# A change to a kernel

A Trainium2 kernel in raw Bass. Each change is traced through the code before it is run; then its result is given, and at the end why.

## The inputs

From the reference program:

~~~python
D_MODEL = 2048
BATCH = 1
SEQ = 256
DEPTH = 1
DEC_BATCH = 8
DEC_SEQ = 1
PAST_LEN = 2048
PAGE_SIZE = 128
N_META = 16
GLA_HEADS = 4
GLA_DK = 128
GLA_DV = 256
GLA_RANK = 16
GLA_TAU = 16.0
GLA_CHUNK = 64
SWA_HEADS = 16
SWA_KV_HEADS = 4
SWA_GROUP = SWA_HEADS // SWA_KV_HEADS
SWA_HD = 64
WINDOW = 128
D_FF = 5632
EPS = 1e-6
GLA_QK = GLA_HEADS * GLA_DK
GLA_V = GLA_HEADS * GLA_DV
SWA_Q = SWA_HEADS * SWA_HD
SWA_KV = SWA_KV_HEADS * SWA_HD
SPLITS = (GLA_QK, GLA_QK, GLA_V, GLA_V, GLA_RANK, SWA_Q, SWA_KV, SWA_KV, D_MODEL, D_MODEL)
IN_PROJ = 2 * GLA_QK + 2 * GLA_V + GLA_RANK + SWA_Q + 2 * SWA_KV + 2 * D_MODEL
kernel_name = "hybrid_gla_swa_macaron_meta_step"
F32 = jnp.float32
_drawn_inputs = setup_inputs
def setup_inputs(seed: int = 0) -> dict:
    key = jax.random.key(seed)
    ks = jax.random.split(key, 32)
    WB = min(WINDOW, PAST_LEN)
    def nrm(k, shape, scale):
        return jax.random.normal(k, shape, F32) * scale
    def gain(k, shape):
        return 1.0 + 0.02 * jax.random.normal(k, shape, F32)
    return {
        "x_prompt": nrm(ks[0], (BATCH, SEQ, D_MODEL), 1.0),
        "x_sample": nrm(ks[1], (DEC_BATCH, DEC_SEQ, D_MODEL), 1.0),
        "cache_meta_k": nrm(ks[2], (DEPTH, DEC_BATCH, N_META, SWA_KV_HEADS, SWA_HD), 1.0),
        "cache_meta_v": nrm(ks[3], (DEPTH, DEC_BATCH, N_META, SWA_KV_HEADS, SWA_HD), 1.0),
        "cache_win_k": nrm(ks[4], (DEPTH, DEC_BATCH, WB, SWA_KV_HEADS, SWA_HD), 1.0),
        "cache_win_v": nrm(ks[5], (DEPTH, DEC_BATCH, WB, SWA_KV_HEADS, SWA_HD), 1.0),
        "state_gla": nrm(ks[6], (DEPTH, DEC_BATCH, GLA_HEADS, GLA_DK, GLA_DV), 1.0),
        "meta_tokens": nrm(ks[7], (N_META, D_MODEL), 1.0),
        "ffn1_norm": gain(ks[8], (DEPTH, D_MODEL)),
        "ffn1_w_in": nrm(ks[9], (DEPTH, D_MODEL, 2 * D_FF), D_MODEL ** -0.5),
        "ffn1_w_out": nrm(ks[10], (DEPTH, D_FF, D_MODEL), D_FF ** -0.5),
        "mix_norm": gain(ks[11], (DEPTH, D_MODEL)),
        "w_in": nrm(ks[12], (DEPTH, D_MODEL, IN_PROJ), D_MODEL ** -0.5),
        "gla_a_up": nrm(ks[13], (DEPTH, GLA_RANK, GLA_QK), GLA_RANK ** -0.5),
        "gla_a_bias": nrm(ks[14], (DEPTH, GLA_QK), 0.1),
        "gla_out_norm": gain(ks[15], (DEPTH, GLA_V)),
        "w_gla_o": nrm(ks[16], (DEPTH, GLA_V, D_MODEL), GLA_V ** -0.5),
        "swa_sinks": nrm(ks[17], (DEPTH, SWA_HEADS), 0.5),
        "w_swa_o": nrm(ks[18], (DEPTH, SWA_Q, D_MODEL), SWA_Q ** -0.5),
        "gate_bias": nrm(ks[19], (DEPTH, 2 * D_MODEL), 0.1),
        "w_out": nrm(ks[20], (DEPTH, D_MODEL, D_MODEL), D_MODEL ** -0.5),
        "ffn2_norm": gain(ks[21], (DEPTH, D_MODEL)),
        "ffn2_w_in": nrm(ks[22], (DEPTH, D_MODEL, 2 * D_FF), D_MODEL ** -0.5),
        "ffn2_w_out": nrm(ks[23], (DEPTH, D_FF, D_MODEL), D_FF ** -0.5),
        "final_norm": gain(ks[24], (D_MODEL,)),
    }
def setup_inputs(seed=0):
    import zlib
    import numpy as np
    out = dict(_drawn_inputs(seed))
    spreads = {}
    factors = {'ffn1_norm': 4.987,
     'gla_out_norm': 59.653,
     'swa_sinks': 64.0,
     'gate_bias': 4.288,
     'ffn2_norm': 21.479,
     'final_norm': 22.479,
     'cache_meta_k': 5.456,
     'cache_meta_v': 4.177,
     'w_swa_o': 3.311}
    for name, (base, spread) in spreads.items():
        noise = np.random.default_rng([zlib.crc32(name.encode()), seed]).standard_normal(out[name].shape)
        drawn = base * np.exp(spread * noise) if base else spread * noise
        out[name] = __import__('jax').numpy.asarray(drawn.astype(out[name].dtype))
    for name, factor in factors.items():
        out[name] = (out[name] * factor).astype(out[name].dtype)
    return out
~~~

## The kernel

This version passes the check below. Parts that the changes do not touch are left out, as marked.

~~~python
from contextlib import ExitStack
import numpy as np
import concourse.bass as bass
from concourse import mybir
ALU = mybir.AluOpType
ACT = mybir.ActivationFunctionType
AX = mybir.AxisListType
F32 = mybir.dt.float32
F32R = mybir.dt.float32r
P = 128
D = 2048
DFF = 5632
KD = D // P
# ... lines 14 to 16 left out
NP_, NS, NM = 256, 8, 16
TR = NP_ + NS
TA = TR + NM
M0 = TR
GH, DK, DV, RANK = 4, 128, 256, 16
TAU = 16.0
CK = 16
NCK = NP_ // CK
NH, HD, WIN = 16, 64, 128
# ... lines 26 to 30 left out
GLA_IN = SWA_IN + 6
GATE_A = GLA_IN + 8
GLA_R = GATE_A + 8
GATE_B = GLA_R + 4
# ... lines 35 to 39 left out
GQ, GK, GV, SQ, SK, SV, KDUP = 0, 4, 8, 16, 24, 26, 28
def build_layer(nc, t):
    ctx = ExitStack()
    with ctx:
# ... lines 44 to 58 left out
        proj = sb("proj", [P, 32, TA])
        rstd = sb("rstd", [P, TA])
        gadT = sb("gadT", [P, TA])
        y3_hi = y_hi[:].rearrange("p (k t) -> p k t", k=KD)
        y3_lo = y_lo[:].rearrange("p (k t) -> p k t", k=KD)
# ... lines 64 to 80 left out
        R = sb("scratch", [P, 6848])
# ... lines 82 to 115 left out
        S = at(3232, GH, DV)
        Pd = at(4256, CK, GH, CK)
        k_tok = at(5280, 512, parts=CK)
        gv_tok = at(5792, 1024, parts=CK)
        a_smp = at(6816, GH, NS)
        kd, edl, eb, qd = (hT[:, GH * i:GH * i + GH, M0:TA] for i in range(4))
        vbuf, dl, attT = proj[:, 16:24, M0:TA], proj[:, 24:28, M0:TA], proj[0:CK, 28:32, M0:TA]
        S0 = R[:, 3136:3136 + 3 * GH * DV].rearrange("p (n h v) -> p n h v", n=3, h=GH)
# ... lines 124 to 127 left out
        r_act, r_sg = a_up[:, 0:TR], gadT[:, 0:TR]
        siga = proj[:, 16:32, 0:TR]
        merged = proj[:, 0:16, 0:TR]
        bank = [ctx.enter_context(nc.psum_tensor(f"bank{i}", [P, 512], F32)) for i in range(8)]
        raw_loaded = [sem("raw_loaded0"), sem("raw_loaded1")]
        hi_split, lo_split = sem("hi_split"), sem("lo_split")
        slab_done, bank_free = sem("slab_done"), sem("bank_free")
# ... lines 135 to 163 left out
        rhi_done, rlo_done, r_sum = sem("rhi_done"), sem("rlo_done"), sem("r_sum")
        n_pick, n_vbc, n_decay, n_state, n_o, n_oT = (
            sem(n) for n in ("n_pick", "n_vbc", "n_decay", "n_state", "n_o", "n_oT"))
        r_sig, siga_done = sem("r_sig"), sem("siga_done")
        r_done = sem("r_done")
# ... lines 169 to 177 left out
        def chunk_cols(c):
            return slice(M0, TA) if c is None else (
                slice(c * CK, (c + 1) * CK) if isinstance(c, int) else bass.ds(c * CK, CK))
        def later(u, n=1):
            return not isinstance(u, int) or u > n
        def key_decay(act, u):
            act.wait_ge(g_dl, u + 1)
            act.activation(edl, dl, ACT.Exp, scale=1.0 / TAU).then_inc(g_edl, 1)
# ... lines 186 to 188 left out
        def start_decay(act, cols, u):
            if later(u, 0):
                act.wait_ge(g_S, 4 * u)
            if later(u):
                act.wait_ge(g_qd, u - 1)
            act.activation(eb, bc[:, :, cols], ACT.Exp, scale=1.0 / TAU).then_inc(g_eb, 1)
        def to_tokens(act, u):
            act.wait_ge(g_vt, u + 1)
            if later(u, 0):
                act.wait_ge(g_kv, u)
            if later(u):
                act.wait_ge(g_o, u - 1)
            act.activation(gv_tok[:, 0:512], bank[4][0:CK, :], ACT.Copy).then_inc(g_vtok, 1)
            act.activation(gv_tok[:, 512:], bank[5][0:CK, :], ACT.Copy).then_inc(g_vtok, 1)
            act.wait_ge(g_kt, u + 1)
            act.activation(k_tok, bank[3][0:CK, :], ACT.Copy).then_inc(g_ktok, 1)
        def out_tile(act, c):
            act.wait_ge(g_o, c + 1)
            act.activation(oT[:, :, chunk_cols(c)], bank[2][:, P:2 * P].rearrange("p (a b) -> p a b", a=8),
                           ACT.Copy).then_inc(g_oT, 1)
# ... lines 209 to 212 left out
        def decay_to_end(dve, c, u):
            if later(u, 0):
                dve.wait_ge(g_kd, u)
            dve.tensor_tensor(dl, bc[:, :, end_col(c)].broadcast_to([P, GH, CK]), bc[:, :, chunk_cols(c)],
                              ALU.subtract).then_inc(g_dl, 1)
        def decayed_keys(dve, c, u):
            if later(u, 0):
                dve.wait_ge(g_kt, u)
            dve.wait_ge(g_edl, u + 1)
            dve.tensor_tensor(kd, proj[:, GK:GK + 4, chunk_cols(c)], edl, ALU.mult).then_inc(g_kd, 1)
# ... lines 223 to 226 left out
        def pair_diffs(dve, c, u):
# ... lines 228 to 230 left out
            dve.tensor_tensor(Pd, by_t(b), by_s(b), ALU.subtract).then_inc(g_diff, 1)
            dve.wait_ge(g_diff, 2 * u - 1)
            dve.tensor_scalar(Pd, Pd, 0.0, None, ALU.min).then_inc(g_diff, 1)
        def pair_products(dve, c, u):
            cols = chunk_cols(c)
            dve.wait_ge(g_exp, u)
            dve.tensor_tensor(Pd, Pd, by_s(proj[:, GK:GK + 4, cols]), ALU.mult).then_inc(g_pk, 1)
            dve.wait_ge(g_pk, u)
            dve.tensor_tensor(Pd, Pd, by_t(proj[:, GQ:GQ + 4, cols]), ALU.mult).then_inc(g_P, 1)
        def attention(dve, u):
            dve.wait_ge(g_att, u)
            dve.tensor_tensor(attT, bank[2][0:CK, 0:GH * CK].rearrange("p (h t) -> p h t", h=GH), causal[:],
                              ALU.mult).then_inc(g_attT, 1)
        def new_state(dve, u):
            dve.wait_ge(g_kv, u + 1)
            if later(u, 0):
                dve.wait_ge(g_o, u)
                dve.wait_ge(g_S, 4 * u)
                dve.wait_ge(g_eb, u + 1)
            for h in range(GH):
                kv = bank[6 + h // 2][:, (h % 2) * DV:(h % 2 + 1) * DV]
                if later(u, 0):
                    dve.scalar_tensor_tensor(S[:, h], S[:, h], eb[:, h, CK - 1:CK], kv, ALU.mult, ALU.add).then_inc(g_S, 1)
                else:
                    dve.tensor_copy(S[:, h], kv).then_inc(g_S, 1)
        def turn(pe, u):
            pe.wait_ge(g_vbuf, u + 1)
            if later(u, 0):
                pe.wait_ge(g_vtok, 2 * u)
            for j in range(8):
                last = pe.transpose(bank[4 + j // 4][0:CK, (j % 4) * P:(j % 4 + 1) * P], vbuf[:, j], ident[:])
            last.then_inc(g_vt, 1)
            pe.wait_ge(g_kd, u + 1)
            if later(u, 0):
                pe.wait_ge(g_ktok, u)
            for h in range(GH):
                last = pe.transpose(bank[3][0:CK, h * DK:(h + 1) * DK], kd[:, h], ident[:])
            last.then_inc(g_kt, 1)
        def attend(pe, u):
            pe.wait_ge(g_P, u)
            if later(u):
                pe.wait_ge(g_oT, u - 1)
            for s in range(CK):
# ... lines 274 to 298 stand in the diff
        def _(sp):
            def load_slab(src, half, b, kt, first=False):
                if not first:
                    sp.wait_ge(lo_split, 2 * half + b - 1)
                sp.dma_start(raw[:, b, 0:kt * P], src).then_inc(raw_loaded[b], 16)
            def load_pairs(w, half0, pairs, kt, i0=0):
                with sp.Fori(i0, pairs) as i:
                    for b in range(2):
                        load_slab(w[bass.ds(i, 1), b], half0 + i, b, kt)
# ... lines 308 to 311 left out
            load_slab(t["w1_in"][0:1, 0], 0, 0, KD, first=True)
            for q in range(1, 4):
                load_tokens(q)
            load_slab(t["w1_in"][0:1, 1], 0, 1, KD, first=True)
# ... lines 316 to 322 left out
            def ffn(w_in, w_out, half0, first=False):
# ... lines 324 to 347 left out
        def _(pool):
# ... lines 349 to 354 left out
            def add_square(h, n_sq, T, tiles=1):
                pool.tensor_tensor(sq[:, 0:T], h, h, ALU.mult).then_inc(sq_done, 1)
# ... lines 357 to 364 left out
            def residual_squares(r, half0, T):
                pool.wait_ge(bank_free, 2 * half0)
                zero_acc(r)
                with pool.Fori(0, KD) as m:
                    pool.wait_ge(bank_free, 2 * half0 + m + 1)
                    pool.wait_ge(acc_done, KD * r + m)
                    add_square(hT[:, bass.ds(m, 1), 0:T], KD * r - KD // 2 + m + 1, T)
            residual_squares(1, SWA_IN - KD // 2, TA)
            pool.wait_ge(bank_free, 2 * GLA_IN)
            pool.dma_start(t["kvT"][:, :, 0:WIN], proj[:, SK:SK + 4, NP_ - WIN:NP_]).then_inc(kv_out, 16)
            pool.dma_start(t["kvT"][:, :, WIN:], proj[:, SK:SK + 4, M0:TA]).then_inc(kv_out, 16)
# ... lines 376 to 389 left out
            pool.wait_ge(vwin_loaded, 16 * (1 + NS))
            pool.dma_start(t["winv"], v_win).then_inc(win_out, 16)
            pool.wait_ge(win_out, 32)
            pool.wait_ge(swa_pe, 1)
            pool.dma_start(v_meta_s, t["v_meta"]).then_inc(vmeta_loaded, 16)
            pool.wait_ge(prep_dve, 9)
            pool.tensor_copy(vbuf, proj[:, GV:GV + 8, M0:TA]).then_inc(g_vbuf, 1)
            def store_state(u):
# ... lines 398 to 415 stand in the diff
            for u in range(NS):
                b = u % 3
                if u >= 3:
                    pool.wait_ge(s0_stored[b], 16 * (u // 3))
                pool.dma_start(S0[:, b], t["state_in"][u]).then_inc(s0_loaded[b], 16)
                if u >= 2:
                    store_state(u - 2)
            for u in range(NS - 2, NS):
                store_state(u)
            pool.wait_ge(on_std, GH)
            for j in range(8):
                if j >= 4:
                    pool.wait_ge(on_g, j - 3)
                pool.tensor_tensor(rsum[:, j % 4], y3_hi[:, j].bitcast(F32), y3_lo[:, j].bitcast(F32),
# ... lines 430 to 432 left out
                pool.tensor_tensor(ow[:, j % 4], ow[:, j % 4], rsum[:, j % 4], ALU.mult).then_inc(on_g, 1)
# ... lines 434 to 436 left out
        def _(act):
            def split_hi(half, b, kt, first=False):
                act.wait_ge(raw_loaded[b], 16 * (half + 1))
                if not first:
                    act.wait_ge(slab_done, 2 * half + b - 1)
                act.activation(w_hi[:, b, 0:kt * P], raw[:, b, 0:kt * P], ACT.Copy).then_inc(hi_split, 1)
# ... lines 443 to 450 left out
            def ffn(half0, f0, s_hi, T, r_next=None, x_next=None, kt_after=KD):
                for c in range(CH):
                    h0 = half0 + c * (FC + KD // 2)
                    def inner(i, kt_next):
                        half, f = h0 + i, f0 + c * FC + i
                        split_hi(half + 1, 0, kt_next)
                        act.wait_ge(bank_free, 2 * half + 1)
                        act.activation(sig[:, 0:T], a_n[:, 0:T], ACT.Sigmoid).then_inc(sig_done, 1)
                        split_hi(half + 1, 1, kt_next)
                        act.wait_ge(s_done, f + 1)
                        act.activation(s_hi[:, bass.ds(i, 1), 0:T], s32[:, 0:T], ACT.Copy).then_inc(shi_done, 1)
# ... lines 462 to 466 left out
                    def outer(i, kt_next, split=True):
                        for b in range(2):
                            if split:
                                split_hi(h1 + i + 1, b, kt_next)
                            if last and x_next is not None:
                                act.wait_ge(bank_free, 2 * (h1 + i) + b + 1)
# ... lines 473 to 520 left out
            for u in range(8):
                half = GLA_IN + u
                split_hi(half + 1, 0, KD)
                if u == 0:
                    act.wait_ge(vtr_done, 1)
                    act.activation(v_tok, bank[2][:].rearrange("p (a b) -> p a b", a=2), ACT.Copy).then_inc(vtok_done, 1)
                    act.activation(v_meta, bank[3][0:NM, 0:256], ACT.Copy).then_inc(vtok_done, 1)
                    act.activation(v_new, bank[4][0:NS, 0:256], ACT.Copy).then_inc(vtok_done, 1)
# ... lines 529 to 534 left out
            act.activation(k_new, proj[:, SK:SK + 2, NP_:TR], ACT.Copy).then_inc(knew_done, 1)
            act.wait_ge(qpad_done, 1)
            for gp in range(2):
                for jp in range(2):
# ... lines 539 to 542 left out
                    act.activation(dst, src, ACT.Copy).then_inc(qpad_done, 1)
            def gate_a(half, m):
                act.activation(siga[:, m], siga[:, m], ACT.Sigmoid, bias=gbias[:, 0, m]).then_inc(siga_done, 1)
            for e in range(8):
# ... lines 547 to 562 left out
                act.wait_ge(bank_free, 2 * half + b + 1)
                gate_a(half, slice(e, e + 1))
                if e == 2:
                    act.wait_ge(kwin_loaded, 32)
                    act.wait_ge(knew_done, 1)
                    act.activation(kT_win[:, :, :, WIN].rearrange("p b g -> p g b"), k_new, ACT.Copy).then_inc(knew_done, 1)
                if e == 3:
                    act.wait_ge(swa_pe, 1)
                    act.activation(sT, bank[2][:, 0:P], ACT.Copy).then_inc(swa_act, 1)
                    act.activation(sT_meta, bank[3][0:NM, 0:P], ACT.Copy).then_inc(swa_act, 1)
# ... lines 573 to 576 left out
                if e == 5:
                    act.wait_ge(prep_dve, 9)
                    act.activation(a_smp, bc[:, :, NP_:TR], ACT.Exp, scale=1.0 / TAU).then_inc(prep_act, 1)
                    key_decay(act, 0)
                    start_decay(act, slice(M0, TA), 0)
                if e == 6:
                    act.wait_ge(swa_pe, 3)
                    act.activation(pTs, bank[3][:, 0:P], ACT.Copy).then_inc(swa_act, 1)
                    act.activation(pTs_meta, bank[3][0:NM, P:2 * P], ACT.Copy).then_inc(swa_act, 1)
                    key_decay(act, 1)
            act.wait_ge(swa_pe, 4)
            for gp in range(2):
# ... lines 589 to 626 stand in the diff
                if u >= 2:
                    act.wait_ge(n_vbc, u - 1)
                act.activation(pick[:, u % 2], ones[0:32 + NS, :], ACT.Copy,
                               scale=pick_scale[0:32 + NS, u:u + 1]).then_inc(n_pick, 1)
            act.activation(v_split.rearrange("p (a b) -> p a b", a=8),
                           ones[0:32 + NS, :].unsqueeze(1).broadcast_to([32 + NS, 8, P]), ACT.Copy,
                           scale=0.0).then_inc(nv_zero, 1)
            act.wait_ge(nv_tr, 1)
            act.wait_ge(nv_zero, 1)
            for q in range(2):
                act.activation(v_split[0:NS, 512 * q:512 * q + 512], bank[4 + q][0:NS, :], ACT.Copy).then_inc(nv_hi, 1)
            pick_token(0)
            for u in range(NS):
                half, b = GATE_B + u // 2, u % 2
# ... lines 641 to 651 stand in the diff
            act.wait_ge(n_o, NS)
            act.activation(oT[:, :, NP_ + NS - 1], bank[3][:, 0:8], ACT.Copy).then_inc(n_oT, 1)
            act.wait_ge(n_oT, NS)
            act.wait_ge(g_oT, NCK)
            act.wait_ge(s0_stored[2], 16 * 2)
            for h in range(GH):
                act.activation(osq[h // 2][:, h % 2 * 2:h % 2 * 2 + 2], oT[:, 2 * h:2 * h + 2, :], ACT.Square).then_inc(on_sq, 1)
            for h in range(GH):
                half, b = GATE_B + 4 + h // 2, h % 2
                split_hi(half + 1, b, KD)
                if h == 0:
                    act.wait_ge(s0_stored[0], 16 * 3)
                    for g in range(GH):
                        act.wait_ge(on_sum, g + 1)
                        act.activation(ostd[:, g], bank[2 + g][:, 0:TR], ACT.Sqrt, bias=eps[:, 0:1],
                                       scale=1.0 / DV).then_inc(on_std, 1)
                if h:
                    for q in range(2 * h - 2, 2 * h):
                        act.wait_ge(on_g, q + 1)
                        act.activation(y3_hi[:, q], ow[:, q % 4], ACT.Copy).then_inc(ohi_done, 1)
                act.wait_ge(bank_free, 2 * half + b + 1)
                gate_b(4 + h)
            for q in range(2 * GH - 2, 2 * GH):
                act.wait_ge(on_g, q + 1)
                act.activation(y3_hi[:, q], ow[:, q % 4], ACT.Copy).then_inc(ohi_done, 1)
            with act.Fori(0, 6) as i:
                for b in range(2):
                    split_hi(MERGE1 + i + 1, b, KD)
            def merged_hi(q):
                act.wait_ge(merged_done, 4 * q if q else KD)
                act.activation(x_hi[:, 4 * q:4 * q + 4, 0:TR], merged[:, 4 * q:4 * q + 4, :], ACT.Copy).then_inc(mhi_done, 1)
            for i in range(4):
                half = MERGE2 + i
                split_hi(half + 1, 0, KD)
                act.wait_ge(bank_free, 2 * half + 1)
                act.activation(sigb, gb_n, ACT.Sigmoid, bias=gbias[:, 1, i:i + 1]).then_inc(sigb_done, 1)
# ... lines 688 to 692 left out
            def w_out(i):
                for b in range(2):
                    split_hi(W_OUT + i + 1, b, KD)
                    act.wait_ge(bank_free, 2 * (W_OUT + i) + b + 1)
# ... lines 697 to 703 left out
        def _(dve):
            def split_lo(half, b, kt):
                dve.wait_ge(hi_split, 2 * half + b + 1)
                dve.tensor_tensor(w_lo[:, b, 0:kt * P], raw[:, b, 0:kt * P], w_hi[:, b, 0:kt * P].bitcast(F32),
                                  ALU.subtract).then_inc(lo_split, 1)
            def tile_lo(r, m, x, T, n):
                dve.wait_ge(xhi_done, n)
                dve.scalar_tensor_tensor(x[1][:, m, 0:T], hT[:, m, 0:T], gains[:, r, m],
                                         x[0][:, m, 0:T].bitcast(F32), ALU.mult, ALU.subtract).then_inc(xlo_done, 1)
            def inverse(r, T):
                dve.wait_ge(std_done, r + 1)
                dve.reciprocal(rstd[:, 0:T], std[:, 0:T]).then_inc(rstd_done, 1)
# ... lines 716 to 809 left out
            def out_lo(u):
                g, q0 = u // 2, (u % 2) * WIN
                dve.wait_ge(sohi_done, 2 * u + 2)
                for jp in range(2):
                    src = bank[6][0:HD, :].rearrange("p (j e q) -> p e j q", j=2, e=2)[:, jp]
                    rows, tiles = slice(64 * jp, 64 * jp + 64), slice(8 + 2 * g, 10 + 2 * g)
                    dve.tensor_tensor(y3_lo[rows, tiles, q0:q0 + WIN], src,
                                      y3_hi[rows, tiles, q0:q0 + WIN].bitcast(F32), ALU.subtract).then_inc(solo_done, 1)
# ... lines 818 to 826 left out
            def gate_a(half, b, m):
                dve.wait_ge(slab_done, 2 * half + b + 1)
                dve.tensor_tensor(siga[:, m], bank[b][:, 0:TR], rstd[:, 0:TR], ALU.mult).then_inc(bank_free, 1)
                split_lo(half + 1, b, KD)
# ... lines 831 to 833 left out
            for e in range(8):
# ... lines 835 to 843 left out
                if e == 4:
# ... lines 845 to 852 left out
                    dve.tensor_scalar(stat[:, 3:4], stat[:, 2:3], -1.0, None, ALU.mult).then_inc(swa_dve, 1)
                    dve.tensor_tensor(stat[:, 4:5], sink_bh[:], stat[:, 2:3], ALU.subtract).then_inc(swa_dve, 1)
                if e == 5:
# ... lines 856 to 860 left out
                    dve.tensor_scalar(ssc, ssc, stat[:, 8:9], None, ALU.mult).then_inc(swa_dve, 1)
                    dve.wait_ge(prep_dve, 4)
                    dve.wait_ge(prep_act, 6)
                    dve.tensor_tensor(spl, mnz, spl, ALU.subtract).then_inc(prep_dve, 1)
                    dve.wait_ge(prep_dve, 5)
                    dve.wait_ge(scan_loaded, 16)
                    for h in range(GH):
                        dve.tensor_tensor_scan(bc[:, h], scan_keep, spl[:, h], 0.0, ALU.mult,
                                               ALU.add).then_inc(prep_dve, 1)
                    dve.wait_ge(prep_dve, 9)
                    decay_to_end(dve, None, 0)
                if e == 6:
                    dve.wait_ge(win_out, 32)
                    decayed_keys(dve, None, 0)
                    decay_to_end(dve, 0, 1)
            decayed_keys(dve, 0, 1)
            dve.wait_ge(swa_pe, 4)
            pair_diffs(dve, 0, 1)
            dve.wait_ge(swa_act, 10)
            for gp in range(2):
                for jp in range(2):
                    hi, src = decode_out(gp, jp, y3_hi)
                    lo, _ = decode_out(gp, jp, y3_lo)
# ... lines 884 to 923 stand in the diff
                dve.tensor_tensor(v_split[32:32 + NS, 512 * q:512 * q + 512], bank[4 + q][0:NS, :],
                                  v_split[0:NS, 512 * q:512 * q + 512].bitcast(F32), ALU.subtract).then_inc(nv_lo, 1)
            dve.wait_ge(g_vbuf, NCK + 1)
            for u in range(NS):
                half, b = GATE_B + u // 2, u % 2
                dve.wait_ge(n_vbc, u + 1)
                for h in range(GH):
                    dve.wait_ge(n_decay, 4 * u + h + 1)
                    dve.scalar_tensor_tensor(S0[:, u % 3, h], bank[4 + h // 2][:, (h % 2) * DV:(h % 2 + 1) * DV],
                                             proj[:, GK + h, NP_ + u:NP_ + u + 1], S0[:, u % 3, h],
                                             ALU.mult, ALU.add).then_inc(n_state, 1)
                dve.wait_ge(slab_done, 2 * half + b + 1)
                dve.tensor_tensor(merged[:, 8 + u], bank[b][:, 0:TR], rstd[:, 0:TR], ALU.mult).then_inc(bank_free, 1)
                split_lo(half + 1, b, KD)
            def gated_norm(h):
                dve.wait_ge(on_rs, h + 1)
                for q in range(2):
# ... lines 941 to 943 left out
                    dve.scalar_tensor_tensor(ow[:, j % 4], oT[:, j], onorm[:, j:j + 1], ors[:, h], ALU.mult,
                                             ALU.mult).then_inc(on_w, 1)
            def branch_lo(h):
                for j in range(2 * h, 2 * h + 2):
                    dve.wait_ge(ohi_done, j + 1)
                    dve.tensor_tensor(y3_lo[:, j], ow[:, j % 4], y3_hi[:, j].bitcast(F32), ALU.subtract).then_inc(olo_done, 1)
            dve.wait_ge(rlo_done, 8)
            for h in range(GH):
                half, b = GATE_B + 4 + h // 2, h % 2
                if h == 0:
                    dve.wait_ge(n_o, NS)
# ... lines 955 to 962 left out
                dve.wait_ge(slab_done, 2 * half + b + 1)
                dve.tensor_tensor(merged[:, 4 + h], bank[b][:, 0:TR], rstd[:, 0:TR], ALU.mult).then_inc(bank_free, 1)
# ... lines 965 to 971 left out
            with dve.Fori(0, 6) as i:
                for b in range(2):
                    n, half = 2 * i + b, MERGE1 + i
                    dve.wait_ge(slab_done, 2 * half + b + 1)
                    dve.tensor_tensor(m1, siga[:, bass.ds(n + 4, 1)], bank[b][:, 0:TR], ALU.mult).then_inc(m_step, 1)
                    dve.tensor_tensor(m2, merged[:, bass.ds(n + 4, 1)], bank[2 + b][:, 0:TR], ALU.mult).then_inc(bank_free, 1)
                    dve.wait_ge(m_step, n + 1)
                    dve.wait_ge(bank_free, 2 * half + b + 1)
                    dve.tensor_tensor(merged[:, bass.ds(n + 4, 1)], m1, m2, ALU.add).then_inc(merged_done, 1)
                    split_lo(half + 1, b, KD)
                    dve.wait_ge(merged_done, n + 1)
            def merged_lo(q):
                dve.wait_ge(mhi_done, q if q else 4)
                dve.tensor_tensor(x_lo[:, 4 * q:4 * q + 4, 0:TR], merged[:, 4 * q:4 * q + 4, :],
                                  x_hi[:, 4 * q:4 * q + 4, 0:TR].bitcast(F32), ALU.subtract).then_inc(mlo_done, 1)
            for i in range(4):
                half = MERGE2 + i
                dve.wait_ge(slab_done, 2 * half + 1)
                dve.tensor_tensor(gb_n, bank[0][:, 0:TR], rstd[:, 0:TR], ALU.mult).then_inc(bank_free, 1)
# ... lines 991 to 994 left out
                dve.wait_ge(slab_done, 2 * half + 2)
                dve.tensor_tensor(m1, siga[:, i], bank[1][:, 0:TR], ALU.mult).then_inc(m_step, 1)
                dve.wait_ge(sigb_done, 13 + i)
                dve.tensor_tensor(m2, sigb, bank[3][:, 0:TR], ALU.mult).then_inc(bank_free, 1)
                dve.wait_ge(m_step, 13 + i)
                dve.wait_ge(bank_free, 2 * half + 2)
# ... lines 1001 to 1005 left out
            with dve.Fori(0, KD // 2) as i:
                for b in range(2):
                    m = bass.ds(2 * i + b, 1)
                    dve.wait_ge(slab_done, 2 * (W_OUT + i) + b + 1)
                    dve.tensor_tensor(hT[:, m, 0:TR], bank[b][:, 0:TR], hT[:, m, 0:TR], ALU.add).then_inc(bank_free, 1)
                    split_lo(W_OUT + i + 1, b, KD)
                    tile_lo(2, m, (y3_hi, y3_lo), TR, 2 * KD + 2 * i + b + 1)
            inverse(2, TR)
            ffn(FFN2, FT, x_hi, x_lo, TR)
            inverse(3, TR)
            for m in range(KD):
                dve.scalar_tensor_tensor(hT[:, m, 0:TR], hT[:, m, 0:TR], gains[:, 3, m:m + 1], rstd[:, 0:TR],
# ... lines 1018 to 1024 stand in the diff
                        ready(k)
# ... lines 1026 to 1039 stand in the diff
                    pe.wait_ge(consts_loaded, 16 * N_CONST)
                    pe.wait_ge(acc2_done, KD // 2)
                    pe.matmul(bank[7][:, 0:T], ones[:], acc2[:, 0:T], start=True, stop=False)
                pe.matmul(bank[7][:, 0:T], ones[:], acc[:, 0:T], start=(r > 0), stop=True).then_inc(sumsq_done, 1)
            def tiles_of_norm(r):
                def ready(k):
                    pe.wait_ge(xlo_done, KD * r + k + 1)
                return ready
            def ffn(half0, f0, x, s, T, r):
                for c in range(CH):
                    h0 = half0 + c * (FC + KD // 2)
                    i0 = 0
                    if c == 0:
                        slab(h0, 0, KD, x, T, ready=tiles_of_norm(r), first=half0 == 0)
                        sum_squares(r, T)
                        slab(h0, 1, KD, x, T, first=half0 == 0)
                        i0 = 1
                    with pe.Fori(i0, FC) as i:
                        for b in range(2):
                            slab(h0 + i, b, KD, x, T)
                    h1 = h0 + FC
                    slab(h1, 0, FC, s, T, ready=lambda k: pe.wait_ge(slo_done, f0 + c * FC + k + 1))
                    slab(h1, 1, FC, s, T)
                    with pe.Fori(1, KD // 2) as i:
                        for b in range(2):
                            slab(h1 + i, b, FC, s, T)
# ... lines 1066 to 1071 left out
            for k in range(KD):
                cols = slice(k * RANK, k * RANK + P)
# ... lines 1074 to 1081 left out
            def values_to_rows():
                pe.wait_ge(bank_free, 2 * GLA_IN)
# ... lines 1084 to 1112 left out
            def weigh_values(u):
                g = u // 2
                cols = slice(g * HD, (g + 1) * HD)
# ... lines 1116 to 1134 left out
            for e in range(8):
# ... lines 1136 to 1147 left out
                if e == 3:
                    pe.wait_ge(knew_done, 2)
                    pe.wait_ge(qpad_done, 5)
                    for b in range(NS):
                        for g in range(2):
                            cols = slice(b * NH + 8 * g, b * NH + 8 * g + 8)
                            pe.matmul(bank[2][:, cols], kT_win[:, b, g, 1:WIN + 1], q_pad[:, b, 8 * g:8 * g + 8], start=True, stop=True)
                            last = pe.matmul(bank[3][0:NM, cols], kT_meta[:, g, b, :], q_pad[:, b, 8 * g:8 * g + 8], start=True, stop=True)
# ... lines 1156 to 1165 left out
                if e == 7:
                    pe.wait_ge(swa_act, 6)
                    turn(pe, 0)
                    pe.wait_ge(vwin_loaded, 16 * (1 + NS))
                    pe.wait_ge(vmeta_loaded, 16)
                    for b in range(NS):
                        for g in range(2):
                            cols = slice(b * NH + 8 * g, b * NH + 8 * g + 8)
                            pe.matmul(bank[2][:, cols], v_win[:, b, g * P:(g + 1) * P], pTs[:, cols], start=True, stop=False)
# ... lines 1175 to 1223 stand in the diff
                    pe.wait_ge(n_oT, NS)
                    for g in range(GH):
                        pe.wait_ge(on_sq, g + 1)
                        pe.matmul(bank[2 + g][:, 0:TR], ones[:], osq[g // 2][:, g % 2 * 2], start=True, stop=False)
                        pe.matmul(bank[2 + g][:, 0:TR], ones[:], osq[g // 2][:, g % 2 * 2 + 1], start=False, stop=True).then_inc(on_sum, 1)
            def branches(half, b, ready=None):
                n = 2 * half + b
                pe.wait_ge(bank_free, n - 1)
                product(bank[2 + b][:, 0:TR], b, range(8, 16), y, TR, n)
                product(bank[b][:, 0:TR], b, range(8), y, TR, n, ready).then_inc(slab_done, 1)
            pe.wait_ge(solo_done, 16)
            pe.wait_ge(on_std, GH)
            branches(MERGE1, 0, ready=lambda k: pe.wait_ge(olo_done, k + 1))
            branches(MERGE1, 1)
            with pe.Fori(1, 6) as i:
                for b in range(2):
                    branches(MERGE1 + i, b)
            for i in range(4):
                slab(MERGE2 + i, 0, KD, x, TR)
                branches(MERGE2 + i, 1)
            pe.wait_ge(bank_free, 2 * W_OUT - 1)
            product(bank[0][:, 0:TR], 0, (*range(4, KD), *range(4)), x, TR, 2 * W_OUT,
                    ready=lambda k: pe.wait_ge(mlo_done, k // 4 or 4)).then_inc(slab_done, 1)
            slab(W_OUT, 1, KD, x, TR)
            with pe.Fori(1, KD // 2) as i:
# ... lines 1249 to 1280 left out
    both = _slabs(_np, cat([x["w_gla_o"][0], x["w_swa_o"][0]], 0), KD)
# ... lines 1282 to 1335 left out
~~~

## The check

Each version is built for the chip and then run in the instruction-level simulator with its race detector on. The run must end, and the outputs must be finite and agree with the reference within bounds. A version can fail by a data race, a semaphore race, a deadlock, NaN or inf, wrong values, a read of memory that it has not written, or a refusal by the build. The simulator fills memory that was never written with NaN and refuses most reads of bytes that still belong to an earlier tile. The race detector takes semaphore waits and drains, with what follows from them, as order. Queue order serves between TensorE's matmuls and transposes, except in the row-tile case below; on another engine it does not order a compute instruction's write after an earlier compute instruction's read, whatever the distance. It also counts as data races, when nothing orders them, two engines on one PSUM bank and 32-partition quadrant, reads included; two matmuls from different row tiles of one tiling mode into one bank and quadrant; and two Pool instructions in which different Q7 cores both read or both write the same 16 partitions, the cores being counted from each operand's start partition. A wait on an engine's compute instruction covers its earlier compute instructions. Most reads of SBUF or PSUM bytes last written under another tensor's name are refused, padding included.

## Change 1, to the kernel above

~~~diff
--- before.py
+++ after.py
@@ -274,25 +274,31 @@
                 last = pe.matmul(bank[2][0:CK, 0:GH * CK], onehot[:, s], Pd[:, s].rearrange("p h t -> p (h t)"),
                                  start=(s == 0), stop=(s == CK - 1))
             last.then_inc(g_att, 1)
-        def keys_by_values(pe, u):
-            if later(u, 0):
+        def keys_by_values(pe, u, h):
+            if h == 0:
+                if later(u, 0):
+                    pe.wait_ge(g_S, 4 * u)
+                pe.wait_ge(g_ktok, u + 1)
+                pe.wait_ge(g_vtok, 2 * u + 2)
+            last = pe.matmul(bank[6 + h // 2][:, (h % 2) * DV:(h % 2 + 1) * DV], k_tok[:, h * DK:(h + 1) * DK],
+                             gv_tok[:, h * DV:(h + 1) * DV], start=True, stop=True)
+            if h == GH - 1:
+                last.then_inc(g_kv, 1)
+        def outputs(pe, u, n):
+            if n == 0:
+                pe.wait_ge(g_qd, u)
                 pe.wait_ge(g_S, 4 * u)
-            pe.wait_ge(g_ktok, u + 1)
-            pe.wait_ge(g_vtok, 2 * u + 2)
-            for h in range(GH):
-                last = pe.matmul(bank[6 + h // 2][:, (h % 2) * DV:(h % 2 + 1) * DV], k_tok[:, h * DK:(h + 1) * DK],
-                                 gv_tok[:, h * DV:(h + 1) * DV], start=True, stop=True)
-            last.then_inc(g_kv, 1)
-        def outputs(pe, u):
-            pe.wait_ge(g_qd, u)
-            pe.wait_ge(g_attT, u)
-            for h in range(GH):
-                for q in range(2):
-                    out = bank[2][:, P + (2 * h + q) * CK:P + (2 * h + q + 1) * CK]
-                    pe.matmul(out, S[:, h, q * P:(q + 1) * P], qd[:, h], start=True, stop=False)
-                    last = pe.matmul(out, gv_tok[:, h * DV + q * P:h * DV + (q + 1) * P], attT[:, h],
-                                     start=False, stop=True)
-            last.then_inc(g_o, 1)
+            if n == 1:
+                pe.wait_ge(g_attT, u)
+                pe.wait_ge(g_vtok, 2 * u + 2)
+            j, h, q = n // 2, n // 4, n // 2 % 2
+            out = bank[2][:, P + j * CK:P + (j + 1) * CK]
+            if n % 2 == 0:
+                pe.matmul(out, S[:, h, q * P:(q + 1) * P], qd[:, h], start=True, stop=False)
+            else:
+                last = pe.matmul(out, gv_tok[:, j * P:(j + 1) * P], attT[:, h], start=False, stop=True)
+                if n == 15:
+                    last.then_inc(g_o, 1)
         block = ctx.enter_context(nc.Block())
         N_CONST = 12
         @block.sync
@@ -398,18 +404,21 @@
                 pool.wait_ge(n_state, 4 * (u + 1))
                 pool.wait_ge(n_o, u + 1)
                 pool.dma_start(t["state_s"][u], S0[:, u % 3]).then_inc(s0_stored[u % 3], 16)
-            def operands(c):
-                cols = chunk_cols(c)
+            def values(c):
                 pool.wait_ge(g_vt, c + 1)
-                pool.tensor_copy(vbuf, proj[:, GV:GV + 8, cols]).then_inc(g_vbuf, 1)
+                pool.tensor_copy(vbuf, proj[:, GV:GV + 8, chunk_cols(c)]).then_inc(g_vbuf, 1)
+            def queries(c):
                 pool.wait_ge(g_eb, c + 2)
-                if not isinstance(c, int) or c:
+                if later(c, 0):
                     pool.wait_ge(g_o, c)
-                pool.tensor_tensor(qd, proj[:, GQ:GQ + 4, cols], eb, ALU.mult).then_inc(g_qd, 1)
-            operands(0)
-            operands(1)
-            with pool.Fori(2, NCK) as c:
-                operands(c)
+                pool.tensor_tensor(qd, proj[:, GQ:GQ + 4, chunk_cols(c)], eb, ALU.mult).then_inc(g_qd, 1)
+            values(0)
+            values(1)
+            queries(0)
+            with pool.Fori(1, NCK - 1) as c:
+                values(c + 1)
+                queries(c)
+            queries(NCK - 1)
             pool.wait_ge(g_S, 4 * (NCK + 1))
             pool.dma_start(t["state_p"], S).then_inc(state_out, 16)
             pool.wait_ge(state_out, 16)
@@ -589,38 +598,40 @@
                 for jp in range(2):
                     dst, src = decode_out(gp, jp, y3_hi)
                     act.activation(dst, src, ACT.Copy).then_inc(swa_act, 1)
-            to_tokens(act, 1)
             pair_decay(act, 1)
-            start_decay(act, chunk_cols(0), 1)
-            def chunk(half, b, c, more=True):
+            key_decay(act, 2)
+            def is_in(u):
+                return not isinstance(u, int) or u <= NCK
+            def chunk(half, b, c, gate):
+                to_tokens(act, c + 1)
+                start_decay(act, chunk_cols(c), c + 1)
                 split_hi(half + 1, b, KD)
-                if more:
-                    key_decay(act, c + 2)
+                if is_in(c + 2):
                     pair_decay(act, c + 2)
+                if is_in(c + 3):
+                    key_decay(act, c + 3)
+                gate(half, b, c)
                 out_tile(act, c)
-                if more:
-                    to_tokens(act, c + 2)
-                    start_decay(act, chunk_cols(c + 1), c + 2)
-            def chunk_and_gate_a(i):
-                for b in range(2):
-                    half = GATE_A + 4 + i
-                    chunk(half, b, 2 * i + b)
-                    act.wait_ge(bank_free, 2 * half + b + 1)
-                    gate_a(half, bass.ds(8 + 2 * i + b, 1))
-            chunk_and_gate_a(0)
+            def gate_a_slab(half, b, c):
+                act.wait_ge(bank_free, 2 * half + b + 1)
+                gate_a(half, slice(c + 8, c + 9) if isinstance(c, int) else bass.ds(c + 8, 1))
+            def gate_r_slab(half, b, c):
+                m = c - 8
+                act.wait_ge(bank_free, 2 * half + b + 1)
+                act.activation(r_sg, r_act, ACT.Sigmoid).then_inc(r_sig, 1)
+                act.wait_ge(r_done, m + 1)
+                act.activation(y3_hi[:, slice(m, m + 1) if isinstance(m, int) else bass.ds(m, 1)], r_act,
+                               ACT.Copy).then_inc(rhi_done, 1)
+            for b in range(2):
+                chunk(GATE_A + 4, b, b, gate_a_slab)
             with act.Fori(1, 4) as i:
-                chunk_and_gate_a(i)
-            def chunk_and_gate_r(i, last=False):
-                for b in range(2):
-                    half, m = GLA_R + i, 2 * i + b
-                    chunk(half, b, 8 + m, more=not (last and b))
-                    act.wait_ge(bank_free, 2 * half + b + 1)
-                    act.activation(r_sg, r_act, ACT.Sigmoid).then_inc(r_sig, 1)
-                    act.wait_ge(r_done, m + 1)
-                    act.activation(y3_hi[:, bass.ds(m, 1)], r_act, ACT.Copy).then_inc(rhi_done, 1)
-            with act.Fori(0, 3) as i:
-                chunk_and_gate_r(i)
-            chunk_and_gate_r(3, last=True)
+                for b in range(2):
+                    chunk(GATE_A + 4 + i, b, 2 * i + b, gate_a_slab)
+            with act.Fori(4, 7) as i:
+                for b in range(2):
+                    chunk(GATE_A + 4 + i, b, 2 * i + b, gate_r_slab)
+            for b in range(2):
+                chunk(GATE_A + 4 + 7, b, NCK - 2 + b, gate_r_slab)
             def gate_b(m):
                 act.activation(merged[:, m], merged[:, m], ACT.Sigmoid, bias=gbias[:, 1, m:m + 1]).then_inc(sigb_done, 1)
             def pick_token(u):
@@ -641,11 +652,11 @@
                 act.wait_ge(s0_loaded[u % 3], 16 * (u // 3 + 1))
                 for h in range(GH):
                     act.activation(S0[:, u % 3, h], S0[:, u % 3, h], ACT.Copy, scale=a_smp[:, h, u:u + 1]).then_inc(n_decay, 1)
+                if u + 1 < NS:
+                    pick_token(u + 1)
                 if u:
                     act.wait_ge(n_o, u)
                     act.activation(oT[:, :, NP_ + u - 1], bank[3][:, 0:8], ACT.Copy).then_inc(n_oT, 1)
-                if u + 1 < NS:
-                    pick_token(u + 1)
                 split_hi(half + 1, b, KD)
                 act.wait_ge(bank_free, 2 * half + b + 1)
                 gate_b(8 + u)
@@ -884,40 +895,47 @@
                     dve.tensor_tensor(lo, src, hi.bitcast(F32), ALU.subtract).then_inc(swa_dve, 1)
             new_state(dve, 0)
             pair_products(dve, 0, 1)
-            def chunk(half, b, c, more=True):
-                if more:
-                    decay_to_end(dve, c + 1, c + 2)
+            decay_to_end(dve, 1, 2)
+            decayed_keys(dve, 1, 2)
+            def is_in(u):
+                return not isinstance(u, int) or u <= NCK
+            def tile(m):
+                return slice(m, m + 1) if isinstance(m, int) else bass.ds(m, 1)
+            def chunk(half, b, c, gate):
+                dve.wait_ge(slab_done, 2 * half + b + 1)
+                dve.tensor_tensor(siga[:, tile(c + 8)] if gate is None else r_act, bank[b][:, 0:TR], rstd[:, 0:TR],
+                                  ALU.mult).then_inc(bank_free, 1)
+                if later(c, 0):
+                    new_state(dve, c)
                 attention(dve, c + 1)
-                if more:
+                if is_in(c + 2):
                     pair_diffs(dve, c + 1, c + 2)
-                    decayed_keys(dve, c + 1, c + 2)
                 split_lo(half + 1, b, KD)
-                if more:
+                if is_in(c + 3):
+                    decay_to_end(dve, c + 2, c + 3)
+                if is_in(c + 2):
                     pair_products(dve, c + 1, c + 2)
-                new_state(dve, c + 1)
-            def chunk_and_gate_a(i):
-                for b in range(2):
-                    half = GATE_A + 4 + i
-                    dve.wait_ge(slab_done, 2 * half + b + 1)
-                    dve.tensor_tensor(siga[:, bass.ds(8 + 2 * i + b, 1)], bank[b][:, 0:TR], rstd[:, 0:TR], ALU.mult).then_inc(bank_free, 1)
-                    chunk(half, b, 2 * i + b)
-            chunk_and_gate_a(0)
+                if is_in(c + 3):
+                    decayed_keys(dve, c + 2, c + 3)
+                if gate is not None:
+                    gate(c - 8)
+            def silu_r(m):
+                dve.wait_ge(r_sig, m + 1)
+                dve.tensor_tensor(r_act, r_act, r_sg, ALU.mult).then_inc(r_done, 1)
+                dve.wait_ge(rhi_done, m + 1)
+                dve.tensor_tensor(y3_lo[:, tile(m)], r_act, y3_hi[:, tile(m)].bitcast(F32), ALU.subtract).then_inc(rlo_done, 1)
+                dve.wait_ge(rlo_done, m + 1)
+            for b in range(2):
+                chunk(GATE_A + 4, b, b, None)
             with dve.Fori(1, 4) as i:
-                chunk_and_gate_a(i)
-            def chunk_and_gate_r(i, last=False):
-                for b in range(2):
-                    half, m = GLA_R + i, 2 * i + b
-                    dve.wait_ge(slab_done, 2 * half + b + 1)
-                    dve.tensor_tensor(r_act, bank[b][:, 0:TR], rstd[:, 0:TR], ALU.mult).then_inc(bank_free, 1)
-                    chunk(half, b, 8 + m, more=not (last and b))
-                    dve.wait_ge(r_sig, m + 1)
-                    dve.tensor_tensor(r_act, r_act, r_sg, ALU.mult).then_inc(r_done, 1)
-                    dve.wait_ge(rhi_done, m + 1)
-                    dve.tensor_tensor(y3_lo[:, bass.ds(m, 1)], r_act, y3_hi[:, bass.ds(m, 1)].bitcast(F32), ALU.subtract).then_inc(rlo_done, 1)
-                    dve.wait_ge(rlo_done, m + 1)
-            with dve.Fori(0, 3) as i:
-                chunk_and_gate_r(i)
-            chunk_and_gate_r(3, last=True)
+                for b in range(2):
+                    chunk(GATE_A + 4 + i, b, 2 * i + b, None)
+            with dve.Fori(4, 7) as i:
+                for b in range(2):
+                    chunk(GATE_A + 4 + i, b, 2 * i + b, silu_r)
+            for b in range(2):
+                chunk(GATE_A + 4 + 7, b, NCK - 2 + b, silu_r)
+            new_state(dve, NCK)
             dve.wait_ge(nv_tr, 1)
             for q in range(2):
                 dve.wait_ge(nv_hi, 2)
@@ -1018,7 +1036,7 @@
                                          ALU.mult, ALU.mult).then_inc(y_done, 1)
         @block.tensor
         def _(pe):
-            def product(out, b, ks, x, T, n, ready=None):
+            def product(out, b, ks, x, T, n, ready=None, beside=None):
                 pe.wait_ge(hi_split, n + 1)
                 for k in ks:
                     if ready is not None:
@@ -1026,14 +1044,18 @@
                     w = w_hi[:, b, k * P:(k + 1) * P]
                     pe.matmul(out, w, x[0][:, k, 0:T], start=(k == ks[0]), stop=False)
                     pe.matmul(out, w, x[1][:, k, 0:T], start=False, stop=False)
+                    if beside is not None:
+                        beside(k)
                 pe.wait_ge(lo_split, n + 1)
                 for k in ks:
                     last = pe.matmul(out, w_lo[:, b, k * P:(k + 1) * P], x[0][:, k, 0:T], start=False, stop=(k == ks[-1]))
+                    if beside is not None and k != ks[-1]:
+                        beside(len(ks) + k)
                 return last
-            def slab(half, b, kt, x, T, ready=None, first=False):
+            def slab(half, b, kt, x, T, ready=None, first=False, beside=None):
                 if not first:
                     pe.wait_ge(bank_free, 2 * half + b - 1)
-                product(bank[b][:, 0:T], b, range(kt), x, T, 2 * half + b, ready).then_inc(slab_done, 1)
+                product(bank[b][:, 0:T], b, range(kt), x, T, 2 * half + b, ready, beside).then_inc(slab_done, 1)
             def sum_squares(r, T):
                 pe.wait_ge(acc_done, KD * (r + 1))
                 if r == 0:
@@ -1175,49 +1197,55 @@
                             last = pe.matmul(bank[2][:, cols], v_meta_s[:, b, g * P:(g + 1) * P], pTs_meta[:, cols], start=False, stop=True)
                     last.then_inc(swa_pe, 1)
             turn(pe, 1)
-            keys_by_values(pe, 0)
-            def chunk(c, more=True):
+            for h in range(GH):
+                keys_by_values(pe, 0, h)
+            def chunk_and_slab(half, b, c, first=False):
+                def beside(i):
+                    if i < 16:
+                        outputs(pe, c, i)
+                    elif i % 2 and i < 24:
+                        keys_by_values(pe, c, (i - 16) // 2)
+                slab(half, b, KD, x, TR, beside=None if first else beside)
                 attend(pe, c + 1)
-                keys_by_values(pe, c + 1)
-                outputs(pe, c + 1)
-                if more:
+                if not isinstance(c, int) or c + 1 < NCK:
                     turn(pe, c + 2)
-            def chunk_and_gate_a(i):
-                for b in range(2):
-                    slab(GATE_A + 4 + i, b, KD, x, TR)
-                    chunk(2 * i + b)
-            chunk_and_gate_a(0)
-            with pe.Fori(1, 4) as i:
-                chunk_and_gate_a(i)
-            with pe.Fori(0, 3) as i:
-                for b in range(2):
-                    slab(GLA_R + i, b, KD, x, TR)
-                    chunk(8 + 2 * i + b)
-            slab(GLA_R + 3, 0, KD, x, TR)
-            chunk(NCK - 2)
-            slab(GLA_R + 3, 1, KD, x, TR)
-            chunk(NCK - 1, more=False)
+            chunk_and_slab(GATE_A + 4, 0, 0, first=True)
+            chunk_and_slab(GATE_A + 4, 1, 1)
+            with pe.Fori(1, 8 - 1) as i:
+                for b in range(2):
+                    chunk_and_slab(GATE_A + 4 + i, b, 2 * i + b)
+            for b in range(2):
+                chunk_and_slab(GATE_A + 4 + 7, b, NCK - 2 + b)
+            for n in range(16):
+                outputs(pe, NCK, n)
+            for h in range(GH):
+                keys_by_values(pe, NCK, h)
             pe.wait_ge(g_vtok, 2 * NCK + 2)
             for j in range(8):
                 last = pe.transpose(bank[4 + j // 4][0:NS, (j % 4) * P:(j % 4 + 1) * P], proj[:, GV + j, NP_:TR], ident[:])
             last.then_inc(nv_tr, 1)
-            def decode_outputs(u):
-                pe.wait_ge(n_state, 4 * u + 4)
-                if u:
-                    pe.wait_ge(n_oT, u)
-                for h in range(GH):
-                    for q in range(2):
-                        last = pe.matmul(bank[3][:, 2 * h + q:2 * h + q + 1], S0[:, u % 3, h, q * P:(q + 1) * P],
-                                         proj[:, GQ + h, NP_ + u:NP_ + u + 1], start=True, stop=True)
-                last.then_inc(n_o, 1)
+            def decode_outputs(u, n):
+                if n == 0:
+                    pe.wait_ge(n_state, 4 * u + 4)
+                    if u:
+                        pe.wait_ge(n_oT, u)
+                h, q = n // 2, n % 2
+                last = pe.matmul(bank[3][:, n:n + 1], S0[:, u % 3, h, q * P:(q + 1) * P],
+                                 proj[:, GQ + h, NP_ + u:NP_ + u + 1], start=True, stop=True)
+                if n == 7:
+                    last.then_inc(n_o, 1)
             pe.wait_ge(nv_lo, 2)
             for u in range(NS):
                 pe.wait_ge(n_pick, u + 1)
+                if u:
+                    pe.wait_ge(n_state, 4 * u)
                 for q in range(2):
                     last = pe.matmul(bank[4 + q][:], pick[:, u % 2], v_split[:, 512 * q:512 * q + 512], start=True, stop=True)
                 last.then_inc(n_vbc, 1)
-                slab(GATE_B + u // 2, u % 2, KD, x, TR)
-                decode_outputs(u)
+                slab(GATE_B + u // 2, u % 2, KD, x, TR,
+                     beside=(lambda i: decode_outputs(u - 1, i // 2) if i % 2 and i < 16 else None) if u else None)
+            for n in range(8):
+                decode_outputs(NS - 1, n)
             for h in range(GH):
                 slab(GATE_B + 4 + h // 2, h % 2, KD, x, TR)
                 if h == 0:
~~~

### Trace

1. The diff, hunk by hunk.
- Hunk 1: `keys_by_values` and `outputs` now issue one matmul per call. `outputs` gains waits `g_S >= 4u` (n=0) and `g_vtok >= 2u+2` (n=1); `g_attT` moves to n=1. Banks 2, 6, 7.
- Hunk 2 (Pool): `operands` splits into `values` (`vbuf`, `g_vt`, `g_vbuf`) and `queries` (`qd`, `g_eb`, `g_o`, `g_qd`); `values` runs one chunk ahead.
- Hunk 3 (ACT): the chunk order becomes `to_tokens(c+1)`, `start_decay(c+1)`, `split_hi`, `pair_decay(c+2)`, `key_decay(c+3)`, gate, `out_tile(c)`; `key_decay(2)` joins the prologue.
- Hunk 4 (ACT decode): `pick_token(u+1)` moves before the `oT` copy.
- Hunk 5 (DVE): `new_state(c)` moves to the start of chunk c; `decay_to_end` and `decayed_keys` run at c+3.
- Hunks 6 and 7 (PE): `product` and `slab` take `beside`.
- Hunk 8 (PE): `outputs(c)` and `keys_by_values(c)` run inside slab c, then `attend(c+1)`, `turn(c+2)`; decode outputs move into the next slab; a wait `n_state >= 4u` is added.

2. Numbering. Unit u is chunk u−1; unit 0 is the meta block. `g_o`, `g_att`, `g_attT`, `g_qd` reach u after unit u; `g_oT` reaches c+1 after `out_tile(c)`; `g_S` reaches 4(u+1) after `new_state(u)`; `g_kv`, `g_eb`, `g_vt`, `g_kt` reach u+1. PE order: turn(1), kv(0), slab0, attend(1), turn(2), slab1[outputs(1), kv(1)], attend(2), turn(3), slab2[outputs(2), kv(2)], and so on.

3. Prologue and first trips: does anything block?
- DVE `decay_to_end(1,2)` waits `g_kd >= 2`, met by `decayed_keys(0,1)`. ACT `key_decay(2)` waits `g_dl >= 3` from that call, and `decayed_keys(1,2)` waits `g_edl >= 3` and `g_kt >= 2` (turn(1)). All are reachable.
- ACT chunk 0: `to_tokens(1)` needs `g_vt 2`, `g_kv 1`, `g_kt 2`, all issued before slab0. `start_decay(1)` needs `g_S 4` from `new_state(0)`.
- PE: attend(1) needs `g_P 1` (prologue). turn(2) needs `g_vbuf 3` (`values(1)`, after `g_vt 2`), `g_vtok 4`, `g_kd 3`, `g_ktok 2`. Slab1 needs the split of ACT chunk 0 and the `split_lo` of DVE chunk 0, which follows `attention(1)` (`g_att 1`) and `pair_diffs(1,2)`. `outputs(1)` needs `g_qd 1` (`queries(0)`, `g_eb 2`), `g_attT 1`, `g_vtok 4`.
- ACT `out_tile(0)` waits `g_o 1` from slab1, whose ACT inputs come earlier in chunk 0. The first trips proceed.

4. Steady trip, c=1 and c=5.
- DVE chunk 1: `slab_done` of slab1, then `new_state(1)` needs `g_kv 2`, `g_o 1`, `g_eb 2`, all present. `attention(2)` needs attend(2), which waits `g_P 2` (DVE chunk 0) and `g_oT 1` (ACT chunk 0).
- ACT chunk 1: `to_tokens(2)` needs turn(2), `g_kv 2`, `g_o 1`. `start_decay(2)` needs `g_S 8` from `new_state(1)`. `key_decay(4)` needs `decay_to_end(3,4)` in DVE chunk 1, after `split_lo`, which needs only ACT's earlier `split_hi`.
- DVE `decayed_keys(3,4)` waits `g_kt 4`: turn(3) needs `g_kd 4` (chunk 0), `g_vtok 6`, `g_ktok 3`, `g_vbuf 4` (`values(2)`, after `g_vt 3`). It does not need slab2.
- c=5 shifts each unit index by 4, with the same edges. No cycle forms.
- The waits inside `pair_diffs` and `pair_decay` are left out.

5. Last trips. `turn(16)` is issued at c=14; `to_tokens(16)` and `start_decay(16)` at ACT c=15; the tail `outputs(16)` waits `g_S 64` from `new_state(15)`; kv(16) gives `g_kv 17`; `new_state(16)` gives `g_S` 68 = 4·(NCK+1), which Pool waits for. `g_vbuf` ends at 1+16 = 17. The counts agree.

6. SBUF reuse.
- `eb`: the write of unit u waits `g_S 4u` (reader `new_state(u−1)`) and `g_qd u−1`.
- `qd`: `queries(c)` waits `g_o c`.
- `gv_tok`, `k_tok`: `to_tokens(u)` waits `g_kv u` and `g_o u−1`.
- `kd`: waits `g_kt u`. `dl` and `edl`: `g_kd u` orders the earlier readers through `g_edl` and `g_dl`.
- `attT`: `attention(c+1)` follows `new_state(c)`, which waits `g_o c`.
- `S`: `outputs(u)` waits `g_S 4u`; `new_state(u)` waits `g_o u`.
Each of these is closed by a printed wait.

7. Accumulation flags. Slab groups use banks 0/1; `outputs` pairs on bank 2 run start then accumulate with only bank 0/1 matmuls between them. Their groups stay intact.

8. Bank 2, PE against DVE. `attention(u)` reads `bank[2][0:CK, 0:GH * CK]`: quadrant 0, columns 0–63. `outputs(u, 0)` writes `bank[2][:, P:P+CK]`: 128 partitions, columns 128–143, so quadrant 0 too. The Trainium skill, "PSUM — Partial Sum Buffer", states that two engines on one bank and quadrant collide even at disjoint columns. The old `outputs` waited `g_attT >= u` before its first matmul. The new code waits `if n == 1: pe.wait_ge(g_attT, u)`, after the n=0 matmul is issued. Is `attention(u)` ordered before n=0 another way?
- The PE waits before n=0 in slab u are `bank_free >= 2*half+b-1`, `hi_split`, `g_qd u`, `g_S 4u`, and those of attend(u) and turn(u+1).
- u=2: `g_S 8` comes from `new_state(1)`, which DVE issues before `attention(2)` in chunk 1. `bank_free` (slab 0's evacuation) is from DVE chunk 0. `g_kd 4` (turn(3)) is `decayed_keys(2,3)`, chunk 0. `g_P 2` is chunk 0.
- `hi_split >= n+1` for slab2 (half H+1, b=0) is ACT's `split_hi(H+1, 0)`, issued in chunk 0. This corrects step 3, which tied slab1 to chunk 0's splits: a split is two slabs ahead, which only loosens that chain. ACT's waits before it carry nothing of chunk 1.
- `g_qd 2`: Pool `queries(1)` follows `g_eb 3` (ACT `start_decay(2)`, after `g_S 8`) and `values(2)` (`g_vt 3`). `g_vtok 6` and `g_ktok 3` come from `to_tokens(2)`. None descends from `g_attT 2`.
- `lo_split` is waited only after the first k loop, too late for n=0.
- u=1: `g_S 4`, `g_kd 3`, `g_P 1` are prologue increments and `g_qd 1` follows `g_eb 2`; `attention(1)` in DVE chunk 0 is covered by none.
So the PE write of `outputs(1, 0)` and the DVE read in `attention(1)` share bank 2, quadrant 0, with nothing ordering them, on every unit.

9. Bank 2, ACT against DVE. `out_tile(c)` reads columns 128–255; `attention(c+2)` follows `g_att c+2`, and attend(c+2) waits `g_oT c+1`. `attention(c+1)` precedes `g_o c+1` through the n=1 wait. That pair is ordered.

10. Banks 3–7. kv(u) waits `g_S 4u` for banks 6/7; turn waits `g_vtok`, `g_ktok`. In decode, banks 4/5 are now closed by `n_state >= 4u`; bank 3 writes wait `n_oT u`. For slab u, `decode_outputs(u−1)` needs `n_oT u−1`, given in ACT trip u−1 after `n_o u−1` from slab u−1. The lambda is used within its own trip. No block arises here.

11. Weighing. No deadlock, count mismatch or illegal operand was found. The fault of step 8 is a missing order between TensorE and VectorE on bank 2, quadrant 0; it rests on waits, not timing, and first appears in slab1 with u=1. The run is expected to stop there with a PSUM bank conflict reported as a data race.

Verdict before the run: it fails with a data race (chance of passing: 5 in 100).

### Result

The version failed with a data race.

~~~text
PsumBankConflict: PSUM bank conflict (core 0): DVE READ(bank2) and the earlier PE WRITE(bank2) both use PSUM bank 2, partitions 0-31, and nothing orders them: the earlier instruction is PE instruction #8466 and engine DVE is only synchronized with PE instructions through #8451.
Prior Instruction I-8565 :  PE Matmult wait:S[g_S]>=4 out=[dt.float32@bank2_set+128:[[512, 128], [1, 16]]] in=[dt.float32@hT_set+3624:[[4480, 128], [1, 16]], dt.float32@scratch_set+3232:[[6848, 128], [1, 128]]] start_tensor_calc=True stop_tensor_calc=False tile_size=(128, 128) tile_position=(0, 0) 
Current Instruction I-3606 : DVE TensorTensor wait:S[g_att]>=1 out=[dt.float32@proj_set+8104:[[8960, 16], [280, 4], [1, 16]]] in=[dt.float32@bank2_set:[[512, 16], [1, 64]], dt.float32@causal_set:[[64, 16], [1, 64]]] op=AluOpType.mult  update:S[g_attT]++1
~~~

## Trying a fix

Step 8 found this: PE #8466, waiting `g_S >= 4`, is `outputs(1, 0)` writing bank 2; the DVE read at `g_att >= 1` is `attention(1)`, which knows PE only through #8451. The `g_attT` wait must stand before n=0, covering every unit and the tail.

~~~diff
--- before.py
+++ after.py
@@ -289,6 +289,6 @@
                 pe.wait_ge(g_qd, u)
                 pe.wait_ge(g_S, 4 * u)
+                pe.wait_ge(g_attT, u)
             if n == 1:
-                pe.wait_ge(g_attT, u)
                 pe.wait_ge(g_vtok, 2 * u + 2)
             j, h, q = n // 2, n // 4, n // 2 % 2
~~~

With `g_attT >= u` ahead of n=0, the DVE read of bank 2 finishes before `outputs(u, 0)` writes. `attention(u)` belongs to DVE chunk u−1 and needs only slab u−1 and `attend(u)`, both issued earlier on TensorE, so the wait should close no cycle. Counts and space stay as they were. The remaining risk is a second fault in the reordered units or the decode loop, some of whose lines are left out; passing is more likely. Chance of passing: 82 in 100.

The patched version passed the check.

The pass confirms the cause: the moved wait puts the bank 2 read before the first write of `outputs`. The patch cures the fault and adds no needless order; it gives up only the start of n=0, and within a slab of the two `k=1` matmuls that stand before n=1, ahead of `attention(u)`. The forecast's "needs only slab u−1 and `attend(u)`" is false: the queued `new_state(u−1)` also waits `g_eb`, for u ≥ 2. The patched version was not run on a chip.

## Why change 1 failed

Two engines on one PSUM bank and 32-partition quadrant must be ordered, whatever their columns. The rule comes from the check and from the Trainium skill, "PSUM — Partial Sum Buffer". Before the change, `pe.wait_ge(g_attT, u)` stood ahead of every matmul of `outputs`.

A chip would be harmed if the two overlapped (not run): that page reports a `PSUM_COLLISION` error, status 1004, and mostly wrong data for the colliding reader.

The trace in hindsight. Step 8 decided it.

- Step 3 is false in "Slab1 needs the split of ACT chunk 0". Slab1 (n = 2H+1) waits `hi_split >= 2H+2`, met before chunk 0, whose `split_hi(half + 1, b)` gives 2H+3 and serves slab2. The same sentence is false about the `split_lo` of DVE chunk 0: slab1 waits `lo_split >= 2H+2`, while that call gives 2H+3 and also serves slab2. Step 8 corrected the first half; the second has the same offset.
- Step 4 is too broad in "The waits inside `pair_diffs` and `pair_decay` are left out": `dve.wait_ge(g_diff, 2 * u - 1)` of `pair_diffs` is printed. Any others stand in left-out lines. The pass of the patched version shows that they bring no deadlock or reported race there.

The trace named no second fault, and the run of the patched version showed none.

To carry over. When a block of matmuls is split into single calls and its waits are spread over the calls, check that every wait guarding the PSUM bank and quadrant comes before the first write, and not only before the matmul that reads the awaited data.
